# A change to a kernel

A Trainium2 kernel in raw Bass. Each change is traced through the code before it is run; then its result is given, and at the end why.

## The inputs

From the reference program:

~~~python
D_MODEL = 1024
BATCH = 1
SEQ = 256
DEPTH = 2
DEC_BATCH = 8
DEC_SEQ = 4
PAST_LEN = 1024
PAGE_SIZE = 128
HEAD_DIM = 64
ROT_DIM = HEAD_DIM // 4
ROPE_THETA = 500000.0
NORM_EPS = 1e-6
SCALE = HEAD_DIM ** -0.5
NEG_INF = -1e30
TINY = 1e-30
FORCE = 1e9
DIL_PATTERNS = ((128, 1), (512, 4), (2048, 16))
N_DIL = len(DIL_PATTERNS)
A_HEADS = 8
A_KV = 2
A_REP = A_HEADS // A_KV
A_WIDTH = A_HEADS * HEAD_DIM
A_QBLOCK = 128
B_WIDTH = D_MODEL // 2
CONV_W = 3
C_HEADS = 8
C_KV = 2
C_REP = C_HEADS // C_KV
C_WIDTH = C_HEADS * HEAD_DIM
CMP_LEN = 32
CMP_STRIDE = 16
CMP_HIDDEN = 2 * HEAD_DIM
SLC_BLOCK = 64
SLC_TOP = 16
WIN_C = 512
BAND = 128
C_QBLOCK = 64
N_NSA_ROWS = 4
N_BRANCH = 3
IN_NAMES = tuple(n for n, _ in IN_SPLITS)
IN_OFFSETS = tuple(int(v) for v in np.cumsum([w for _, w in IN_SPLITS])[:-1])
N_IN = sum(w for _, w in IN_SPLITS)
kernel_name = 'hybrid_dilated_conv_nsa_decoder_step'
~~~

The reference program's inputs, by name, type and shape:

~~~text
x_prompt: float32 [1, 256, 1024]
x_sample: float32 [8, 4, 1024]
cache_dil1_kv: float32 [2, 8, 128, 2, 2, 64]
cache_dil4_kv: float32 [2, 8, 512, 2, 2, 64]
cache_dil16_kv: float32 [2, 8, 1024, 2, 2, 64]
cache_win_kv: float32 [2, 8, 512, 2, 2, 64]
state_conv: float32 [2, 8, 2, 512]
cache_nsa_kv: float32 [2, 80, 128, 4, 2, 64]
page_table: int32 [8, 8]
norm_g: float32 [2, 1024]
w_in: float32 [2, 1024, 9752]
conv_w: float32 [2, 3, 512]
cmp_pe_k: float32 [2, 32, 64]
cmp_pe_v: float32 [2, 32, 64]
cmp_wk1: float32 [2, 2048, 128]
cmp_wk2: float32 [2, 128, 64]
cmp_wv1: float32 [2, 2048, 128]
cmp_wv2: float32 [2, 128, 64]
w_up_a: float32 [2, 512, 1024]
w_up_b: float32 [2, 512, 1024]
w_up_c: float32 [2, 512, 1024]
w_out: float32 [2, 1024, 1024]
final_norm_g: float32 [1024]
~~~

## The kernel

This version passes the check below. Parts that the changes do not touch are left out, as marked.

~~~python
import concourse.bass as bass
from concourse import mybir
import collections
import itertools
import numpy as np
FP32 = mybir.dt.float32
BF16 = mybir.dt.bfloat16
I32 = mybir.dt.int32
R32 = mybir.dt.float32r
ALU = mybir.AluOpType
ACT = mybir.ActivationFunctionType
AX = mybir.AxisListType
P = 128
D_MODEL = 1024
KT = D_MODEL // P
DEPTH = 2
SEQ = 256
REQ = 8
NEW = 4
NS = REQ * NEW
T = SEQ + NS
# ... lines 22 to 28 stand in the diff
HD = 64
HALF_ROT = 8
THETA = 500000.0
KV = 2
REP = 4
# ... lines 34 to 43 left out
NCS = (PAST - CMP_LEN) // CMP_STRIDE + 1
# ... lines 45 to 49 left out
RB = REQ // HB
PARTS = (P, P, NS)
TOK0 = (0, P, 2 * P)
G_TOK = 7
KEYED = ("d1", "d4", "d16", "win", "slc")
NK = len(KEYED)
VW = NK * P
VCOL = {n: P * i for i, n in enumerate(KEYED)}
A_TYPES = ("d1", "d4", "d16")
STEP = 4
CLASS = SEQ // STEP
# ... lines 61 to 63 left out
TILES = [("k", t) for t in KEYED] + [("cmp", 0), ("cmp", 1)] + [("q", t, r) for t in range(4) for r in range(REP)] + \
        [("v", t) for t in KEYED]
V_SLC = TILES.index(("v", "slc"))
V_FIRST, K_SLC = TILES.index(("v", "d1")), TILES.index(("k", "slc"))
# ... lines 68 to 81 left out
    at, out = 0, {}
# ... lines 83 to 87 left out
    layer = 0
def of_layer(key, layer):
    return (Now.layer if layer is None else layer, key)
class Signal:
    def __init__(self, nc, name, keys, by=1):
        self.sem, self.by, self.name = nc.alloc_semaphore(name), by, name
        self.place = {k: i + 1 for i, k in enumerate(keys)}
        assert len(self.place) == len(keys), name
        self.raised = 0
    def inc(self, key, layer=None):
        self.raised += 1
        assert self.place[of_layer(key, layer)] == self.raised, (self.name, key)
        return self.sem, self.by
    def at(self, key, layer=None):
        return self.sem, self.by * self.place[of_layer(key, layer)]
class Ring:
# ... lines 104 to 110 left out
        self.slot, self.nth, self.fills, self.last = {}, {}, {}, {}
# ... lines 112 to 120 left out
    def buf(self, key, layer=None):
        return self.slot[of_layer(key, layer)]
    def fill(self, key, layer=None):
        return self.full[self.buf(key, layer)], self.by
    def is_full(self, key, layer=None):
        return self.full[self.buf(key, layer)], self.by * self.fills[of_layer(key, layer)]
    def release(self, key):
        k = of_layer(key, None)
        assert k not in self.released, k
        self.released.add(k)
        return self.free[self.slot[k]], 1
    def is_free(self, key):
        return self.free[self.buf(key)], self.nth[of_layer(key, None)] - 1
    def is_used(self, key, layer=None):
        return self.free[self.buf(key, layer)], self.nth[of_layer(key, layer)]
# ... lines 136 to 140 left out
def by_class(z):
    lead = " ".join("pqr"[0:len(z.shape) - 1])
    return z.rearrange(f"{lead} (m c) -> {lead} c m", c=STEP)
# ... lines 144 to 158 left out
def steps(layer):
# ... lines 160 to 162 left out
    def of_tile(kind, n):
        return (kind, ("tok", n // 4) if n < len(TILES) else ("feat", 0), n % 4)
    def tile_splits(*places):
        return [of_tile(kind, n) for n in places for kind in ("round", "split")]
    for i in range(len(TILES)):
        out.append(("proj", i))
        if i == 0:
# ... lines 170 to 172 left out
            else:
                out += [of_tile("split", 3), ("root",), ("rots",)]
        elif i < 4:
            out += tile_splits(*({1: (4,), 2: (5, 6), 3: (7,)}, {1: (4, 5), 2: (6,), 3: (7,)})[layer][i])
        else:
            last_low = [("nlow", KT - 1)] if NORM_AT.get(i - 2) == KT - 1 else []
# ... lines 179 to 185 stand in the diff
                out.append((kind, NORM_AT[z]))
        if i in ROPE_AT:
            out.append(("rope",) + ROPE_AT[i])
        if i == TILES.index(("cmp", 1)):
            out.append(("pairs",))
    units, feats = prompt_units(), list(FEATS)
    out += [("vturn", 1), ("vturn", 2), ("gc",), ("score", units[0]), ("vturn", 3), ("vturn", 0)]
# ... lines 193 to 196 left out
    def ahead(kind):
        return [(kind, ("feat", n // 4), n % 4) for n in itertools.islice(coming[kind], 1)]
    pieces = [(hb, kind, bp, lh) for hb in range(HB) for kind in range(2) for bp in range(2) for lh in range(2)]
# ... lines 200 to 206 stand in the diff
        if i:
            out.append(("score", u))
        out += {14: [("pv", units[12])], 15: [("pv", units[13])]}.get(i, [])
# ... lines 210 to 212 left out
        out += [("exp", u)] + next_feat() + second("round") + late + [("scale", u)] + second("split") + [("gct",)] * (i == 0)
        out += {5: [("pvs", "A", 0)], 9: [("pvs", "A", 1)], 13: [("pvs", "C", 0)]}.get(i, [])
        out += blocks.get((i, 0), [])
# ... lines 216 to 219 left out
        out += blocks.get((i, 1), [])
# ... lines 221 to 282 left out
    for layer in range(DEPTH):
# ... lines 284 to 291 left out
def trunk_program(nc, a, o):
    ALL = program_steps()
    STEPS = [s for layer, s in ALL if layer == 0]
    LAYERS = range(DEPTH)
# ... lines 296 to 312 left out
    ident = sb("ident", [P, P])
# ... lines 314 to 336 left out
    v_prompt = kvp[:, 0:2 * VW].rearrange("p (t n) -> p t n", t=2)
    v_new, v_stack = kvp[0:NS, 3968:3968 + VW], kvp[0:3 * NS, 3968:3968 + P]
    v_padded = kvp[:, 3968 + VCOL["win"]:3968 + VW]
# ... lines 340 to 346 left out
    g_hid, g_hidp, g_hidt = [old[:, 2820 + 64 * i:2820 + 64 * i + 2 * KV * NCP] for i in range(3)]
    w_gc = sb("w_gc", [P, KT, 32])
    gct = sb("gct", [P, 3, 24])
# ... lines 350 to 360 stand in the diff
    qTC = sb("qTC", [P, REP, SEQ])
    kT = sb("kT", [P, NK, SEQ])
    ktf = kT[:, :, :].rearrange("p t n -> p (t n)")
    kcr, kct = ktf[:, 0:256], ktf[:, 256:512]
    kTn = sb("kTn", [P, NK, NS])
# ... lines 366 to 373 left out
    PT = sb("PT", [P, 2, 768])
    swapped = PT[:, :, :].rearrange("p s n -> p (s n)")[:, 0:REP * T].rearrange("p (r n) -> p r n", r=REP)
    short_r, PT_r = rounded("short", [P, 3072]), rounded("PT", [P, WT, T])
    oT_high = [short_r[:, WT * T * i:WT * T * (i + 1)].rearrange("p (k n) -> p k n", k=WT) for i in range(2)] + \
        [PT_r[:, :, :]]
    xg_high = short_r[:, 0:KT * T].rearrange("p (k n) -> p k n", k=KT)
    xg_low = rounded("kvp", [P, 4608])[:, 0:KT * T].rearrange("p (k n) -> p k n", k=KT)
# ... lines 381 to 386 stand in the diff
    oT_low = [rounded(f"oT_{m}", [P, WT, T]) for m in "abc"]
    long_r, qTC_r = rounded("long", [P, 14, T]), rounded("qTC", [P, 2, T])
# ... lines 389 to 401 left out
    ysb = old[:, 1874:1874 + n_ext]
    ustate = sb("ustate", [P, WT, 2 + REQ * 2])
    ustart = sb("ustart", [P, WT, REQ, 2])
    conv_w = sb("conv_w", [P, WT, 3])
    tanh = sb("tanh", [P, 4, T])
    prod = sb("prod", [P, T])
    page_high = [qTC_high[:, :], rounded("tanh", [P, 4 * T], "_pages")[:, 0:1024]]
    raw_k = [oT[1][:, 0:4, :], prod[:, :].unsqueeze(1)]
    w2 = sb("w2", [P, 2, HD])
    pe_c = sb("pe_c", [P, 2, 16])
# ... lines 412 to 415 left out
    def col(at, n=1):
        return small[:, at:at + n]
    rn, eps = col(0, 3), col(3)
    rn_class, rn_tile = col(44, STEP), col(48, 2)
# ... lines 420 to 430 left out
    least, which, hitv, dropv = col(173), col(174), col(176, 16), col(192, 16)
    sgt = sb("sgt", [P, HB, 3, HEADS])
    ps = [nc.alloc_psum_tensor(f"bank{i}", [P, 512], FP32) for i in range(8)]
# ... lines 434 to 436 left out
    for layer, s in ALL:
# ... lines 438 to 460 left out
    PJ = Ring(nc, "proj_bank", pj_keys, 2)
    TR = Ring(nc, "turn_bank", tr_keys, 2)
# ... lines 463 to 465 left out
    pj = lambda k: ps[PJ.buf(k)]
    tr = lambda k: ps[2 + TR.buf(k)]
# ... lines 468 to 545 left out
        hb, kind, bp, lh = piece
# ... lines 547 to 549 left out
    def piece_rows(z, piece):
        _, _, bp, lh = piece
        rows = z[:, 2048 * bp:2048 * (bp + 1)].rearrange("p (m n) -> p m n", m=16)
# ... lines 553 to 557 left out
    sig = lambda name, keys, by=1: Signal(nc, name, layered(keys), by)
# ... lines 559 to 564 left out
    inverted = Signal(nc, "norm_factor_ready", all_of("root"))
# ... lines 566 to 590 left out
    zeroed = sig("blocks_zeroed", ["all"])
    kc_done = sig("kc_roped", ["p", 0, 1])
    cexpd = sig("cmp_probs_ready", [0, 1])
    smaxed = sig("row_max_ready", [s[1:] for s in of("sexp")])
    sexpd = sig("row_probs_ready", [s[1:] for s in of("sexp")])
    cnormed = sig("cmp_probs_normed", [0, 1])
    so_done = sig("rows_out_ready", of("soA", "soC"))
    b_ready = sig("mixer_b_ready", list(range(WT)))
    o_rounded = sig("outputs_rounded", list(range(3)))
    merged = sig("merged", [s[1:] for s in of("up") if s[2]])
    pv_done = sig("values_weighted", [s for s in of("pv", "pvs", "spv") if s[-1] not in FILLS_BANK + ("slc1",) and s[0:2] != ("pvs", "A")])
    dchain = nc.alloc_semaphore("dve_link")
    stored, stored_new = nc.alloc_semaphore("prompt_stored"), nc.alloc_semaphore("new_stored")
    copied = nc.alloc_semaphore("caches_copied")
# ... lines 605 to 612 stand in the diff
    x_stored, x_back = nc.alloc_semaphore("x_stored"), nc.alloc_semaphore("x_back")
    set_up, y_ready, y_out = [nc.alloc_semaphore(n) for n in ("set_up", "y_ready", "y_out")]
    tanhs = [s for s in STEPS if s[0] == "gate" or (s[0] == "feat" and s[1][0] == "z")]
    tanh_slot = {s: i % 4 for i, s in enumerate(tanhs)}
# ... lines 617 to 620 left out
        before = tanhs[i - 4]
# ... lines 622 to 639 left out
        before = PTR.before(key)
        return pt_used(*before) if before else (None, 0)
    def big_used(layer, key):
        kind = key[0]
# ... lines 644 to 655 left out
        kind, which, hb, h = key
# ... lines 657 to 684 left out
    def load_pages(queue, key, z, numbers):
        kind, which, hb, h = key
# ... lines 687 to 694 left out
        for i in page_share(key, z):
            b, g = divmod(i, PAGES)
            src = a["pool"][Now.layer, bass.ds(numbers[hb][i], 1), :, which + 2 * (kind == "slc"), :]
            queue.dma_start(pgb(key)[:, b, g, :], src.rearrange("a p n -> (a p) n")).then_inc(*PG[z].fill(key))
    with nc.Block() as block:
        @block.sync
        def _(sp):
# ... lines 702 to 724 left out
            for layer in LAYERS:
# ... lines 726 to 734 left out
                for key in loads:
# ... lines 736 to 746 left out
                    if key == ("gate", 0, 0):
                        sp.wait_ge(*pages_used(layer, ("slc", 0, 0, 1)))
                    elif key == ("gate", 0, 2):
                        sp.wait_ge(*pages_used(layer, ("slc", 0, 1, 1)))
# ... lines 751 to 780 left out
                    else:
                        sp.dma_start(dst, src).then_inc(*ring_of(key).fill(key))
# ... lines 783 to 785 left out
                    if key == ("feat", 5):
                        sp.wait_ge(*SC.is_full(("score", ("A", 1, REP - 1), KV - 1)))
                        sp.dma_start(long[:, :], a["w1"][layer]).then_inc(*w1_in.inc("all"))
# ... lines 789 to 800 left out
        def _(pool):
# ... lines 802 to 805 left out
            def store(dst, src, done=stored_new):
                pool.dma_start(dst, src).then_inc(done, 16)
                return 1
            n_stores, n_new = 0, 0
            for layer, s in ALL:
                Now.layer = layer
                k = s[0]
                if (layer, s) == (1, ("root",)):
                    pool.wait_ge(*PJ.is_used(("down", 1, 3), 0))
                    pool.dma_start(x_kept, x[:, :, :]).then_inc(x_stored, 16)
                elif s == ("rope", "k", 0, 1):
# ... lines 817 to 822 stand in the diff
                elif s == ("vturn", 0):
# ... lines 824 to 830 stand in the diff
                    nk = P * (u[1] + 1)
                    pool.wait_ge(*weighed.at(u))
                    for z in range(2):
# ... lines 834 to 837 left out
                elif k == "pages":
                    if s[1] == 1:
                        pool.wait_ge(*u_state.at("all"))
                        n_new += store(o["conv_state_out"][layer], ustate[:, :, :])
                    for page_key in page_keys[2 * s[1]:2 * s[1] + 2] if s[1] < 2 else page_keys[4:]:
                        load_pages(pool, page_key, 0, numbers)
            assert n_stores == PROMPT_STORES * DEPTH and n_new == NEW_STORES * DEPTH
            pool.wait_ge(stored, 16 * n_stores)
            pool.wait_ge(stored_new, 16 * n_new)
        @block.tensor
        def _(pe):
            mm = nc.tensor.matmul
# ... lines 850 to 861 left out
            def transposes(key, parts):
                wait(pe, TR.is_free(key))
                for i, (out, in_) in enumerate(parts):
                    n = in_.shape[0]
                    last = nc.tensor.transpose(out, in_, ident[0:n, 0:n])
                last.then_inc(*TR.fill(key))
            for layer, s in ALL:
                Now.layer = layer
                k = s[0]
                if k == "root":
                    pe.wait_ge(set_up, 8)
                    wait(pe, TR.is_free(s))
                    if layer < DEPTH:
                        pe.wait_ge(*summed.at(("square", KT - 1)))
                        mm(tr(s)[:, 0:T], ones[:, :], total[:, 0:T], start=True, stop=True).then_inc(*TR.fill(s))
                        continue
                    pe.wait_ge(*summed.at(("square", KT - 2)))
                    for n, part in enumerate((total, squared_x[(KT - 1) % 2])):
                        if n:
                            pe.wait_ge(*squared.at(("square", KT - 1)))
                        for tt in range(3):
                            last = mm(tr(s)[:, tt:tt + 1], part[:, P * tt:P * (tt + 1)], ones[:, 0:1],
                                      start=(n == 0 and tt == 0), stop=(n == 1), skip_group_check=True)
                    last.then_inc(*TR.fill(s))
# ... lines 886 to 899 stand in the diff
                    for tt, n in enumerate(PARTS):
                        last = mm(tr(s)[:, P * tt:P * tt + n], rn[:, tt:tt + 1].to_broadcast([P, P]), ident[:, 0:n],
                                  start=True, stop=True, skip_group_check=True)
                    last.then_inc(*TR.fill(s))
                elif k == "proj":
# ... lines 905 to 907 left out
                    if (layer, s[1]) == (0, 0):
# ... lines 909 to 918 left out
                        last.then_inc(*PJ.fill(s))
                        continue
                    precise(pj(s)[:, 0:T], lambda c: (wh[:, c, :], wl[:, c, :]),
                            lambda c: (xg_high[:, c, :], xg_low[:, c, :]), KT, ("tok", g), q4,
                            lambda c: x_split.at(("start", c))).then_inc(*PJ.fill(s))
                elif k == "gc":
                    wait(pe, PJ.is_free(s))
                    pe.wait_ge(*gc_scaled.at("all"))
                    for c in range(2):
                        for j in range(4):
                            last = mm(pj(s)[32 * j:32 * (j + 1), 0:T], w_gc[:, 2 * j + c, :], x[:, 2 * j + c, :],
                                      start=(c == 0), stop=(c == 1), skip_group_check=True)
                    last.then_inc(*PJ.fill(s))
                elif k == "gct":
# ... lines 933 to 936 left out
                    for tt in range(3):
                        last = mm(tr(s)[:, 32 * tt:32 * tt + 24], gcT_padded[:, P * tt:P * (tt + 1)],
                                  group_sum[:, :], start=True, stop=True, skip_group_check=True)
                    last.then_inc(*TR.fill(s))
                elif k == "vturn":
                    j = s[1]
# ... lines 943 to 958 stand in the diff
                    wait(pe, PJ.is_free(s))
                    if i == 0:
# ... lines 961 to 963 left out
                    precise(pj(s)[:, 0:T], lambda c: (wh[:, c, :], wl[:, c, :]),
                            lambda c: (xnT_high[:, c, :], xnT_low[:, c, :]), KT, item, q4).then_inc(*PJ.fill(s))
                elif k == "score":
# ... lines 967 to 974 left out
                    if br == "A":
                        for t in range(3):
                            for h in range(2):
                                mine = slice(P * qt + CLASS * h, P * qt + CLASS * (h + 1))
                                cols = slice(SEQ + CLASS * (t - 1), SEQ + CLASS * t) if t else slice(0, SEQ)
                                for g, rows in enumerate(head_rows):
# ... lines 981 to 983 left out
                                    if (t, h) == (2, 1):
                                        last.then_inc(*SC.fill(s + (g,)))
                        continue
                    for i, t in enumerate(unit_types(u)):
                        for g, rows in enumerate(head_rows):
                            last = mm(sc(s + (g,))[:, i * nk:(i + 1) * nk], qTC[rows, r, P * qt:P * (qt + 1)],
                                      kT[rows, KEYED.index(t), 0:nk], start=True, stop=True, skip_group_check=True)
                            if i == 1:
                                last.then_inc(*SC.fill(s + (g,)))
# ... lines 993 to 1000 left out
                elif k == "pvs":
# ... lines 1002 to 1006 left out
                    for i, (t, kb) in enumerate(unit_chunks(last_unit)):
                        for h in range(2 if t == "d4 and d16" else 1):
                            for g in range(KV):
                                rows = slice(HD * g, HD * (g + 1))
                                if t == "d4 and d16":
                                    mine = slice(CLASS * h, CLASS * (h + 1))
# ... lines 1013 to 1015 left out
                                else:
                                    vals = VCOL[t] + HD * g
                                    last = mm(heads[rows, :, :], v_prompt[:, kb, vals:vals + HD],
                                              four_heads[:, KV * i + g, :, :], start=(i == 0), stop=False,
                                              skip_group_check=True)
                    last.then_inc(*(O.fill(okey) if br == "A" else pv_done.inc(s)))
                elif k == "pv":
# ... lines 1023 to 1034 left out
                    last.then_inc(*(O.fill(okey) if u in FILLS_BANK else pv_done.inc(s)))
                elif k == "ghid":
                    pe.wait_ge(*w1_in.at("all"))
                    pe.wait_ge(*paired.at("all"))
# ... lines 1039 to 1045 left out
                    last.then_inc(*PJ.fill(s))
                elif k == "ghidt":
                    pe.wait_ge(*PJ.is_used(("ghid",)))
                    transposes(s, [(tr(s)[:, 0:P], g_rows)])
                elif k == "gkc":
# ... lines 1051 to 1058 left out
                    last.then_inc(*PJ.fill(s))
                elif k == "gates":
                    pe.wait_ge(*TR.is_used(("gct",)))
                    wait(pe, PJ.is_free(s))
                    for hb in range(HB):
                        last = mm(pj(s)[:, 32 * hb:32 * hb + 24], pick[:, hb, :], gct[:, 2, :], start=True, stop=True,
                                  skip_group_check=True)
                    last.then_inc(*PJ.fill(s))
                elif k == "cscore":
# ... lines 1068 to 1071 left out
                    mm(sc(s)[:, 0:256], identb[:, :], masks[:, m0:m1], start=True, stop=False,
                       skip_group_check=True)
# ... lines 1074 to 1077 left out
                    last.then_inc(*SC.fill(s))
# ... lines 1079 to 1082 left out
                elif k == "cpv":
# ... lines 1084 to 1092 left out
                    if qt == 0:
                        last.then_inc(*O.fill(okey))
                elif k == "hid":
# ... lines 1096 to 1112 left out
                    last.then_inc(*(PJ.fill(key) if lh else half_done.inc(s[1:])))
                elif k == "kc":
# ... lines 1115 to 1119 left out
                    last.then_inc(*TR.fill(s))
                elif k == "vc":
# ... lines 1122 to 1128 left out
                    last.then_inc(*PJ.fill(s))
                elif k == "sscore":
# ... lines 1131 to 1135 left out
                    elif what == "win":
                        pe.wait_ge(*BIG.is_full(("win", hb)))
# ... lines 1138 to 1162 left out
                    else:
                        z = int(what[-1])
                        for pg in PG:
                            for h in range(2):
                                pe.wait_ge(*pg.is_full(("slc", 0, hb, h)))
# ... lines 1168 to 1170 left out
                    last.then_inc(*SC.fill(s))
# ... lines 1172 to 1175 left out
                elif k == "imp":
# ... lines 1177 to 1179 left out
                    mm(pj(s)[:, 0:NBLK + 1], PTc[hb][:, :], overlap[:, :], start=True, stop=True)\
                        .then_inc(*PJ.fill(s))
                elif k == "impsum":
# ... lines 1183 to 1185 left out
                    mm(bank_for(s)[:, 0:NBLK + 1], same_q[:, :], impt, start=True, stop=True).then_inc(*ring_for(s).fill(s))
# ... lines 1187 to 1196 left out
                elif k == "spv":
# ... lines 1198 to 1203 left out
                    if what in ("d4", "mix"):
# ... lines 1205 to 1207 left out
                        for c in range(n):
                            for b in range(RB):
                                last = mm(out[32 * b:32 * (b + 1), 0:P], pt[:, P * c + 32 * b:P * c + 32 * (b + 1)],
# ... lines 1211 to 1217 stand in the diff
                        for c in range(4):
                            for b in range(RB):
                                last = mm(out[32 * b:32 * (b + 1), P:2 * P], pt[:, P * c + 32 * b:P * c + 32 * (b + 1)],
                                          vals[:, b, 4 + c, :], start=False, stop=False, skip_group_check=True)
                    elif what == "cnew":
                        pe.wait_ge(*PJ.is_used(("vc", hb)))
                        mm(out[:, P:2 * P], pt[:, 0:P], v_padded[:, 0:P], start=False, stop=True, skip_group_check=True)
                        mm(out[:, 2 * P:3 * P], pt[:, P:2 * P], v_padded[:, P:2 * P], start=False, stop=False,
                           skip_group_check=True)
                        for b in range(RB):
                            rows = slice(64 * (b % 2), 64 * (b % 2) + NCS)
                            last = mm(out[32 * b:32 * (b + 1), 3 * P:4 * P], PTc[hb][rows, 32 * b:32 * (b + 1)],
                                      vcs[hb][rows, P * (b // 2):P * (b // 2 + 1)], start=False, stop=True,
                                      skip_group_check=True)
                    else:
                        z = int(what[-1])
                        for pg in PG:
                            for h in range(2):
                                pe.wait_ge(*pg.is_full(("slc", 1, hb, h)))
# ... lines 1237 to 1242 left out
                    last.then_inc(*(O.fill(okey) if what == "slc1" else pv_done.inc(s)))
# ... lines 1244 to 1247 left out
                elif k == "gate":
# ... lines 1249 to 1251 left out
                    precise(pj(s)[:, 0:T], lambda c: (wh[:, c, :], wl[:, c, :]),
                            lambda c: (xnT_high[:, c, :], xnT_low[:, c, :]), KT, ("gate", fh, i), q4)\
                        .then_inc(*PJ.fill(s))
                elif k == "up":
# ... lines 1256 to 1259 left out
                    precise(pj(s)[:, 0:T], lambda c: (wh[:, c, :], wl[:, c, :]),
                            lambda c: (oT_high[i][:, c, :], oT_low[i][:, c, :]), WT, ("up", fh, i), q4)\
                        .then_inc(*PJ.fill(s))
                elif k == "down":
# ... lines 1264 to 1266 left out
                    precise(pj(s)[:, 0:T], lambda c: (wh[:, c, :], wl[:, c, :]),
                            lambda c: (m_high[c], m_low[c]), KT, ("down", nh), q4,
                            lambda c: merged.at((c // 4, 2, c % 4))).then_inc(*PJ.fill(s))
        @block.scalar
        def _(act):
# ... lines 1272 to 1274 left out
            for layer, s in ALL:
                Now.layer = layer
                k = s[0]
                if k == "start":
# ... lines 1279 to 1287 left out
                    f(xg_high[:, i, :] if layer < DEPTH else xg[:, i, :], x[:, i, :], ACT.Identity,
                      scale=gT[:, layer, i:i + 1]).then_inc(*x_rounded.inc(s))
# ... lines 1290 to 1296 left out
                elif k == "root":
                    act.wait_ge(*TR.is_full(s))
                    dst, src = (rnB, tr(s)[:, 0:T]) if layer < DEPTH else (rn, tr(s)[:, 0:3])
# ... lines 1300 to 1311 stand in the diff
                elif k == "proj" and TILES[s[1]][0] != "cmp":
                    i = s[1]
                    act.wait_ge(*PJ.is_full(s))
                    kind = TILES[i][0]
# ... lines 1316 to 1327 stand in the diff
                    act.wait_ge(*TR.is_full(s))
# ... lines 1329 to 1337 stand in the diff
                            factors = [rn_tile[:, j - 1:j], rn_class[:, 2 * j - 2:2 * j - 1], rn_class[:, 2 * j - 1:2 * j],
                                       rn[:, j - 1:j]]
                            for i, factor in enumerate(factors):
# ... lines 1341 to 1353 stand in the diff
                        act.wait_ge(first_in[q], 16)
                    elif item == FIRST:
                        act.wait_ge(first_half_in[q // 2], 16 * (layer + 1))
# ... lines 1357 to 1365 left out
                    elif item == ("up", 0, 0):
                        act.wait_ge(*(PJ.is_full(("gate", 0, 0, 1)) if q < 2 else pv_done.at(("spv", 1, "cnew"))))
                        if q == 2:
                            act.wait_ge(stored_new, 16 * NEW_STORES * (layer + 1))
# ... lines 1370 to 1379 left out
                elif k == "gc":
                    act.wait_ge(*PJ.is_full(s))
                    f(gcT, pj(s)[:, 0:T], ACT.Copy).then_inc(*PJ.release(s))
                elif k == "gct":
# ... lines 1384 to 1386 left out
                    last.then_inc(*TR.release(s))
                elif k == "feat":
                    kind, kt = s[1:]
                    if kind == "h":
# ... lines 1391 to 1393 left out
                        f(hsb[:, :], pj(s)[:, 0:T], ACT.Copy).then_inc(*PJ.release(s))
# ... lines 1395 to 1415 left out
                elif k == "pturn":
# ... lines 1417 to 1420 left out
                    for j in turns_in(s[1]):
# ... lines 1422 to 1424 left out
                        f(pt_place(u, j), tr(key)[:, 0:cols].rearrange("p (b n) -> p b n", n=P), ACT.Copy)\
                            .then_inc(*TR.release(key))
                elif k == "ghid":
                    act.wait_ge(*PJ.is_full(s))
                    f(g_rows, pj(s)[:, 0:P], ACT.Copy).then_inc(*PJ.release(s))
                elif k == "ghidt":
                    act.wait_ge(*TR.is_used(s))
                    f(g_hidt, g_hidp, ACT.Tanh, scale=0.5).then_inc(*hid_tanh.inc(s))
                elif k == "wround":
                    kind, part = s[1:]
                    if kind == 0:
                        act.wait_ge(*PJ.is_full(("ghid",)))
# ... lines 1437 to 1442 left out
                    f(W1_HIGH[kind][part], long[:, at:at + 1024], ACT.Copy).then_inc(*w1_rounded.inc(s[1:]))
# ... lines 1444 to 1457 left out
                elif k == "htail":
                    key = ("hid",) + s[1:]
                    act.wait_ge(*PJ.is_used(key))
                    f(hidt, hidp, ACT.Tanh, scale=0.5).then_inc(*hid_tanh.inc(key))
                elif k in ("gkc", "kc"):
# ... lines 1463 to 1465 left out
                    if k == "gkc":
                        act.wait_ge(*zeroed.at("all"))
                        blocks = vcz.rearrange("p (g j d) -> p g j d", g=KV, j=REP)
# ... lines 1469 to 1471 left out
                    last.then_inc(*ring_for(s).release(s))
                elif k == "vc":
                    act.wait_ge(*PJ.is_full(s))
                    f(vcs[s[1]], pj(s)[:, 0:2 * P], ACT.Copy, scale=0.5).then_inc(*PJ.release(s))
# ... lines 1476 to 1479 left out
                elif k == "cturn":
                    act.wait_ge(*TR.is_full(s))
                    f(cpt(s[1]), tr(s)[:, 0:256], ACT.Copy).then_inc(*TR.release(s))
                elif k == "sturn":
# ... lines 1484 to 1489 left out
                    f(ptb(s)[0:n, 0:cols], tr(s)[0:n, 0:cols], ACT.Copy).then_inc(*TR.release(s))
                elif k == "osplit":
# ... lines 1492 to 1497 left out
                    f(oT_high[i], oT[i][:, :, :], ACT.Copy).then_inc(*o_rounded.inc(i))
# ... lines 1499 to 1504 left out
                elif k == "cmpt":
# ... lines 1506 to 1508 left out
                    last.then_inc(*TR.release(s))
                elif k == "gate":
                    act.wait_ge(*PJ.is_full(s))
                    act.wait_ge(*tanh_free(s))
                    f(tanh[:, tanh_slot[s], :], pj(s)[:, 0:T], ACT.Tanh, scale=0.5).then_inc(*PJ.release(s))
        @block.vector
        def _(dve):
# ... lines 1516 to 1520 left out
            for rows in PTc:
                v.memset(rows[:, :], 0.0).then_inc(set_up, 1)
# ... lines 1523 to 1546 left out
            for layer, s in ALL:
# ... lines 1548 to 1569 left out
                elif k == "root":
                    dve.wait_ge(*TR.is_used(s))
                    if layer < DEPTH:
                        v.reciprocal(rnB, rnB).then_inc(*inverted.inc(s))
                        dve.wait_ge(*inverted.at(s))
                        continue
                    v.reciprocal(rn, rn).then_inc(*inverted.inc(s))
# ... lines 1577 to 1581 left out
                elif k == "proj" and TILES[s[1]][0] == "cmp":
                    dve.wait_ge(*PJ.is_full(s))
                    v.tensor_tensor(raw_cmp[:, TILES[s[1]][1], :], pj(s)[:, 0:T], rnB, ALU.mult).then_inc(*PJ.release(s))
# ... lines 1585 to 1619 left out
                elif k == "rope":
# ... lines 1621 to 1640 left out
                    else:
# ... lines 1642 to 1646 left out
                        for kv in range(KV):
                            rows = slice(HD * kv, HD * (kv + 1))
# ... lines 1649 to 1653 left out
                elif k == "pairs":
                    for kind in range(2):
                        dve.wait_ge(*PJ.is_used(("proj", TILES.index(("cmp", kind)))))
                    dve.wait_ge(*layer_in.at("all"))
                    v.scalar_tensor_tensor(w_gc[:, :, :], w_gc[:, :, :], 0.5,
                                           gT[:, layer, :].unsqueeze(2).to_broadcast([P, KT, 32]), ALU.mult, ALU.mult)\
                        .then_inc(*gc_scaled.inc("all"))
# ... lines 1661 to 1665 left out
                    last.then_inc(*paired.inc("all"))
                elif k == "feat":
                    kind, kt = s[1:]
                    if kind == "h":
                        if kt == 0:
                            dve.wait_ge(*layer_in.at("all"))
# ... lines 1672 to 1677 left out
                    if kind == "c":
                        dve.wait_ge(*PJ.is_used(("feat", "h", kt)))
                        v.tensor_tensor(uext[:, 2:SEQ + 2], pj(s)[:, 0:SEQ], hsb[:, 0:SEQ], ALU.mult)
                        v.tensor_tensor(un[:, :, 2:6], pj(s)[:, SEQ:T].rearrange("p (b t) -> p b t", t=NEW),
                                        hsb[:, SEQ:T].rearrange("p (b t) -> p b t", t=NEW), ALU.mult)\
                            .then_inc(*PJ.release(s))
# ... lines 1684 to 1692 left out
                        if kt == WT - 1:
                            last.then_inc(*u_state.inc("all"))
                    elif kind == "b":
                        v.tensor_tensor(prod[:, 0:SEQ], pj(s)[:, 0:SEQ], ysb[:, 0:SEQ], ALU.mult)
                        v.tensor_tensor(prod[:, SEQ:T].rearrange("p (b t) -> p b t", t=NEW),
                                        pj(s)[:, SEQ:T].rearrange("p (b t) -> p b t", t=NEW),
                                        conv_window(ysb)[:, :, 0:NEW], ALU.mult).then_inc(*PJ.release(s))
                    elif kind == "zb":
# ... lines 1701 to 1703 left out
                        v.scalar_tensor_tensor(part, tn, 1.0, pj(s)[:, 0:T], ALU.add, ALU.mult).then_inc(*PJ.release(s))
                        dve.wait_ge(*PJ.is_used(s))
                        v.tensor_tensor(part, part, prod[:, :], ALU.mult).then_inc(*b_ready.inc(kt))
                        dve.wait_ge(*b_ready.at(kt))
                    else:
                        dve.wait_ge(*tanh_done.at(s))
                        tn = tanh[:, tanh_slot[s], :]
                        v.scalar_tensor_tensor(oT[0 if kind == "za" else 2][:, kt, :], tn, 1.0, pj(s)[:, 0:T],
                                               ALU.add, ALU.mult).then_inc(*PJ.release(s))
# ... lines 1713 to 1742 left out
                elif k == "scale":
# ... lines 1744 to 1753 left out
                    else:
# ... lines 1755 to 1758 left out
                        gates = gct[:, qt, 8:24].rearrange("p (z g r) -> p z g r", z=2, g=KV)[:, :, :, r]
# ... lines 1760 to 1772 left out
                elif k == "ghidt":
# ... lines 1774 to 1776 left out
                    rows = by_kind(tr(s)[:, 0:P])
# ... lines 1778 to 1818 left out
                elif k in ("gkcr", "kc"):
# ... lines 1820 to 1830 left out
                    if k == "gkcr":
                        for g in range(KV):
                            rows = slice(HD * g, HD * (g + 1))
# ... lines 1834 to 1944 left out
                elif k in ("sgateA", "sgateC"):
# ... lines 1946 to 1948 left out
                    for par in range(2):
                        rows = slice(HD * par, HD * (par + 1))
# ... lines 1951 to 1980 left out
def constants():
# ... lines 1982 to 2034 left out
    for hb in range(HB):
        mine = jn // NEW == RB * hb + rb[:, None]
# ... lines 2037 to 2040 left out
    at, total = mask_at()
# ... lines 2042 to 2061 left out
    at, cols = 0, {}
# ... lines 2063 to 2123 left out
def kernel(**inputs):
# ... lines 2125 to 2150 left out
    def rows(*zs):
# ... lines 2152 to 2164 left out
~~~

## The check

Each version is built for the chip and then run in the instruction-level simulator with its race detector on. The run must end, and the outputs must be finite and agree with the reference within bounds. A version can fail by a data race, a semaphore race, a deadlock, NaN or inf, wrong values, a read of memory that it has not written, or a refusal by the build. The simulator fills memory that was never written with NaN and refuses most reads of bytes that still belong to an earlier tile.

## Change 1, to the kernel above

~~~diff
--- before.py
+++ after.py
@@ -22,7 +22,7 @@
 PROMPT_STORES = 3
 POOL_PAGES = 15
 POOL_PAGES_FIRST = 8
-NEW_STORES = 3
+NEW_STORES = 6
 PAST = 1024
 PAGE = 128
 PAGES = PAST // PAGE
@@ -179,7 +179,7 @@
             out += last_low + tile_splits(*[n for n in (i + 4,) if n < len(TILES) + SPLIT_AHEAD])
         if (layer, i) == (0, 3):
             out += [("root",), ("rots",)]
-        if i == (2 if layer else 5):
+        if i == 12:
             out.append(("rnt",))
         for kind, z in (("nround", i - 1), ("nlow", i - 2), ("norm", i)):
             if z in NORM_AT and (kind, NORM_AT[z]) not in out:
@@ -200,7 +200,7 @@
     begun = iter(pieces)
     begin = lambda: [(kind,) + z for z in itertools.islice(begun, 1) for kind in ("pround", "psplit")]
     w1_split = lambda kind, part: [("wround", kind, part), ("wsplit", kind, part)]
-    blocks = {(1, 1): [("gates",)], (4, 1): [("vstack",)], (10, 0): [("ghid",)],
+    blocks = {(1, 1): [("gates",)], (10, 0): [("ghid",)],
               (11, 0): [("ghidt",)], (12, 0): [("gkc",)], (13, 0): [("cscore", 0)], (14, 0): [("cturn", 0)],
               (14, 1): [("cpv", 0), ("gateC", 0)], (15, 0): [("cscore", 1)] + begin(), (15, 1): begin()}
     for i, u in enumerate(units):
@@ -350,11 +350,11 @@
     oT = [sb(f"oT_{m}", [P, WT, T]) for m in "abc"]
     raw_q = [oT[0], oT[2], oT[1], oT[0]]
     raw_v = oT[2]
-    v_near, v_win = raw_v[:, 0, :], raw_v[:, 3, :]
-    v_far = raw_v[:, 1:3, :].rearrange("p t n -> p (t n)")
-    far_blocks = v_far[:, 0:2 * SEQ].rearrange("p (c t m) -> p t c m", c=STEP, t=2)
-    def new_tokens(i):
-        return v_far[:, 2 * SEQ + NS * (i - 1):2 * SEQ + NS * i] if i in (1, 2) else raw_v[:, i, SEQ:T]
+    v_flat = raw_v[:, :, :].rearrange("p t n -> p (t n)")
+    v_near, v_far = v_flat[:, 0:SEQ], v_flat[:, SEQ:3 * SEQ]
+    v_fresh, v_win = v_flat[:, 3 * SEQ:3 * SEQ + 4 * NS], v_flat[:, 3 * SEQ + 4 * NS:4 * T]
+    near_blocks = v_near.rearrange("p (c m) -> p c m", c=STEP)
+    far_blocks = v_far.rearrange("p (c t m) -> p t c m", c=STEP, t=2)
     qTA = long[:, 0:3 * REP * SEQ].rearrange("p (t r n) -> p t r n", t=3, r=REP)
     w1 = long[:, :].rearrange("p (k l n) -> p k l n", k=2, l=16)
     mT = long[:, 0:KT * T].rearrange("p (k n) -> p k n", k=KT)
@@ -381,6 +381,7 @@
     xg = short[:, 0:KT * T].rearrange("p (k n) -> p k n", k=KT)
     rnB, total = short[:, KT * T:(KT + 1) * T], short[:, (KT + 1) * T:(KT + 1) * T + 3 * P]
     squared_x = [PT[:, i, 0:3 * P] for i in range(2)]
+    rn_rows = PT[:, 0, 0:5 * P]
     rot_n = kvp[:, KT * T:(KT + 2) * T].rearrange("p (z n) -> p z n", z=2)
     gcT_padded = short[:, 2048 + KT * 32:2048 + KT * 32 + 3 * P]
     gcT = gcT_padded[:, 0:T]
@@ -605,8 +606,8 @@
     x_in = [nc.alloc_semaphore(f"x{i}_in") for i in range(KT // 2)]
     first_of_all_in, first_rounded, first_split = (nc.alloc_semaphore("first_half_" + z) for z in ("in", "rounded", "split"))
     first_in = [nc.alloc_semaphore(f"first_weights{q}_in") for q in range(4)]
+    by_row_ready = sig("norm_factor_by_row", ["all"])
     g_in, const_in, late_in = [nc.alloc_semaphore(n) for n in ("norm_g_in", "constants_in", "late_constants_in")]
-    v_stacked = Signal(nc, "new_values_stacked", [(z, "all") for z in LAYERS])
     FIRST = gate_keys[0]
     first_half_in = [nc.alloc_semaphore(f"half_{i}_of_first_gate_in") for i in range(2)]
     x_kept = nc.dram_tensor("x_kept", [P, KT, T], FP32).ap()
@@ -817,6 +818,14 @@
                     pool.wait_ge(*roped.at(("k", 0, 1)))
                     n_stores += store(o["keys_prompt"][layer], kT[:, :, :], stored)
                     n_new += store(o["keys_new"][layer], kTn[:, :, :])
+                elif k == "rnt":
+                    pool.wait_ge(*inverted.at(("root",)))
+                    fresh = rnB[:, SEQ:T].unsqueeze(1).to_broadcast([P, P // NS, NS])
+                    nc.gpsimd.tensor_copy(rn_rows[:, 0:P].rearrange("p (j t) -> p j t", t=NS), fresh)
+                    for c in range(STEP):
+                        one = by_class(rnB[:, 0:SEQ])[:, c, :].unsqueeze(1).to_broadcast([P, 2, CLASS])
+                        last = nc.gpsimd.tensor_copy(rn_rows[:, P * (c + 1):P * (c + 2)].rearrange("p (h m) -> p h m", h=2), one)
+                    last.then_inc(*by_row_ready.inc("all"))
                 elif k == "pairs":
                     pool.wait_ge(*PJ.is_used(("proj", TILES.index(("cmp", 1)))))
                     n_stores += store(o["raw_rows"][layer], raw_cmp, stored)
@@ -824,7 +833,9 @@
                     for j in (3, 0):
                         pool.wait_ge(*TR.is_used(("vturn", j)))
                     n_stores += store(o["values_prompt"][layer], v_prompt, stored)
-                    n_new += store(o["values_new"][layer], v_new)
+                    for i in range(len(A_TYPES)):
+                        n_new += store(o["values_new"][layer][:, P * i:P * (i + 1)], v_stack[NS * i:NS * (i + 1), :])
+                    n_new += store(o["values_new"][layer][:, VCOL["win"]:VW], v_new[:, VCOL["win"]:VW])
                 elif k == "scale" and s[1][0] == "C":
                     u = s[1]
                     slot = UNITS.index(u) % 2
@@ -886,14 +897,12 @@
                 elif k == "rnt":
                     pe.wait_ge(*inverted.at(("root",)))
                     pe.wait_ge(const_in, 16 * len(CONSTS))
-                    ordered = by_class(rnB[0:1, 0:SEQ])
+                    pe.wait_ge(*by_row_ready.at("all"))
+                    rows = [rnB[:, 0:P], rnB[:, P:SEQ]] + [rn_rows[:, P * i:P * (i + 1)] for i in range(STEP + 1)]
                     wait(pe, TR.is_free(s))
-                    for c in range(STEP):
-                        for h in range(2):
-                            mm(tr(s)[CLASS * h:CLASS * (h + 1), 3 + c:4 + c], ordered[:, c, :], ident[0:1, 0:1],
-                               start=True, stop=True, skip_group_check=True)
-                    transposes(s, [(tr(s)[0:PARTS[tt], tt:tt + 1], rnB[0:1, TOK0[tt]:TOK0[tt] + PARTS[tt]])
-                                   for tt in range(3)])
+                    for i, z in enumerate(rows):
+                        last = mm(tr(s)[:, i:i + 1], z, ident[:, 0:1], start=True, stop=True, skip_group_check=True)
+                    last.then_inc(*TR.fill(s))
                 elif k == "spread":
                     pe.wait_ge(*inverted.at(("root",)))
                     wait(pe, TR.is_free(s))
@@ -943,16 +952,13 @@
                     for i in [V_SLC] if j == 0 else range(V_FIRST + 2, V_FIRST + 4):
                         pe.wait_ge(*PJ.is_used(("proj", i)))
                     if j == 0:
-                        transposes(s, [(tr(s)[0:PARTS[tt], P * tt:P * (tt + 1)],
-                                        prod[:, TOK0[tt]:TOK0[tt] + PARTS[tt]]) for tt in range(3)])
+                        transposes(s, [(tr(s)[:, P * tt:P * (tt + 1)], prod[:, t0:t0 + P])
+                                       for tt, t0 in enumerate((0, P, T - P))])
                     else:
-                        if j < 3:
-                            mine, c = slice(P * (j - 1), P * j), 2 * (j - 1)
-                            sources = [v_near[:, mine], v_far[:, P * c:P * (c + 1)], v_far[:, P * (c + 1):P * (c + 2)],
-                                       v_win[:, mine]]
-                        else:
-                            sources = [new_tokens(i) for i in range(4)]
-                        transposes(s, [(tr(s)[0:PARTS[j - 1], P * i:P * (i + 1)], z) for i, z in enumerate(sources)])
+                        mine, c = slice(P * (j - 1), P * j), 2 * (j - 1)
+                        sources = [v_fresh] if j == 3 else \
+                            [v_near[:, mine], v_far[:, P * c:P * (c + 1)], v_far[:, P * (c + 1):P * (c + 2)], v_win[:, mine]]
+                        transposes(s, [(tr(s)[:, P * i:P * (i + 1)], z) for i, z in enumerate(sources)])
                 elif k == "feat":
                     i = FEATS.index(s[1:])
                     item = ("feat", i // 4)
@@ -1211,7 +1217,7 @@
                                           vals[:, b, c0 + c, :], start=(what == "d4" and c == 0), stop=False,
                                           skip_group_check=True)
                     elif what == "anew":
-                        pe.wait_ge(*v_stacked.at("all"))
+                        pe.wait_ge(*TR.is_used(("vturn", 3)))
                         last = mm(out[:, 0:P], pt[0:3 * NS, 0:P], v_stack, start=False, stop=True, skip_group_check=True)
                     elif what == "win":
                         vals = bigb(("win", hb))[:, :].rearrange("p (b c n) -> p b c n", b=RB, c=8)
@@ -1300,12 +1306,12 @@
                     f(dst, src, ACT.Sqrt, bias=eps, scale=1.0 / D_MODEL).then_inc(*TR.release(s))
                 elif k == "rnt":
                     act.wait_ge(*TR.is_full(s))
-                    f(rn[:, 0:2], tr(s)[:, 0:2], ACT.Copy)
+                    f(rn, tr(s)[:, 0:3], ACT.Copy)
                     f(rn_class, tr(s)[:, 3:3 + STEP], ACT.Copy)
                     for h in range(2):
                         rows = slice(CLASS * h, CLASS * (h + 1))
-                        f(rn_tile[rows, :], tr(s)[rows, 3 + h:3 + STEP:2], ACT.Copy)
-                    f(rn[0:NS, 2:3], tr(s)[0:NS, 2:3], ACT.Copy).then_inc(*TR.release(s))
+                        last = f(rn_tile[rows, :], tr(s)[rows, 3 + h:3 + STEP:2], ACT.Copy)
+                    last.then_inc(*TR.release(s))
                 elif k == "nround":
                     act.wait_ge(*normed.at(("norm", s[1])))
                     f(xnT_high[:, s[1], :], xnT[:, s[1], :], ACT.Copy).then_inc(*norm_rounded.inc(s))
@@ -1316,12 +1322,14 @@
                     if TILES[i] in RAW_AFTER:
                         act.wait_ge(*roped.at(RAW_AFTER[TILES[i]]))
                     dst = raw_q[TILES[i][1]][:, TILES[i][2], :] if kind == "q" else raw_k[i // K_SLC][:, i % K_SLC, :] \
-                        if kind == "k" else prod[:, :] if i == V_SLC else raw_v[:, i - V_FIRST, :]
-                    if kind == "v" and TILES[i][1] in A_TYPES:
+                        if kind == "k" else prod[:, :]
+                    if kind == "v" and i != V_SLC:
                         t = i - V_FIRST
-                        classes = far_blocks[:, t - 1, :, :] if t else v_near[:, 0:SEQ].rearrange("p (c m) -> p c m", c=STEP)
-                        f(classes, by_class(pj(s)[:, 0:SEQ]), ACT.Copy)
-                        f(new_tokens(t), pj(s)[:, SEQ:T], ACT.Copy).then_inc(*PJ.release(s))
+                        if TILES[i][1] in A_TYPES:
+                            f(far_blocks[:, t - 1, :, :] if t else near_blocks, by_class(pj(s)[:, 0:SEQ]), ACT.Copy)
+                        else:
+                            f(v_win, pj(s)[:, 0:SEQ], ACT.Copy)
+                        f(v_fresh[:, NS * t:NS * (t + 1)], pj(s)[:, SEQ:T], ACT.Copy).then_inc(*PJ.release(s))
                         continue
                     f(dst, pj(s)[:, 0:T], ACT.Copy, scale=SCALE if kind == "q" else 1.0).then_inc(*PJ.release(s))
                 elif k == "vturn":
@@ -1329,9 +1337,10 @@
                     j = s[1]
                     if j == 0:
                         slc = slice(VCOL["slc"], VCOL["slc"] + P)
-                        for tt, n in enumerate(PARTS):
-                            last = f(v_prompt[:, tt, slc] if tt < 2 else v_new[:, slc], tr(s)[0:n, P * tt:P * (tt + 1)],
-                                     ACT.Identity, scale=rn[0:n, tt:tt + 1])
+                        for tt in range(3):
+                            rows = slice(P - NS, P) if tt == 2 else slice(0, P)
+                            last = f(v_prompt[:, tt, slc] if tt < 2 else v_new[:, slc], tr(s)[rows, P * tt:P * (tt + 1)],
+                                     ACT.Identity, scale=rn[rows, tt:tt + 1])
                         last.then_inc(*TR.release(s))
                     else:
                         if j < 3:
@@ -1341,13 +1350,10 @@
                                 last = f(v_prompt[:, j - 1, P * i:P * (i + 1)], tr(s)[:, P * i:P * (i + 1)], ACT.Identity,
                                          scale=factor)
                         else:
-                            last = f(v_new[:, 0:512], tr(s)[0:NS, :], ACT.Identity, scale=rn[0:NS, 2:3])
+                            f(v_stack, tr(s)[0:3 * NS, 0:P], ACT.Identity, scale=rn[0:3 * NS, 2:3])
+                            last = f(v_new[:, VCOL["win"]:VCOL["win"] + P], tr(s)[3 * NS:P, 0:P], ACT.Identity,
+                                     scale=rn[3 * NS:P, 2:3])
                         last.then_inc(*TR.release(s))
-                elif k == "vstack":
-                    act.wait_ge(*TR.is_used(("vturn", 3)))
-                    for t in range(1, 3):
-                        last = f(v_stack[NS * t:NS * (t + 1), :], v_new[:, P * t:P * (t + 1)], ACT.Copy)
-                    last.then_inc(*v_stacked.inc("all"))
                 elif k == "round":
                     item, q = s[1:]
                     if (layer, item) == (0, ("tok", 0)):
~~~

### Trace

1. Hunks in order.
- `NEW_STORES` goes 3 to 6.
- Step `rnt` moves from i=5 (layer 0) and i=2 (layer 1) to i=12.
- Step `vstack` is dropped.
- `raw_v` (oT[2]) is re-cut into near, far, fresh and win.
- `rn_rows` is a new view of PT slot 0, columns 0:640.
- Signal `by_row_ready` is added and `v_stacked` removed.
- Pool gains five copies at `rnt` and stores `values_new` in four pieces.
- PE `rnt` becomes seven N=1 matmuls.
- PE `vturn` 0 and 3 transpose full 128 columns.
- `anew` waits on the turn ring.
- ACT `rnt`, `proj` and `vturn` follow the new layouts.

2. Store count. Per layer: `keys_new` 1, three `v_stack` stores, one win/slc store, `conv_state_out` 1. That is 6, so `n_new == NEW_STORES * DEPTH` gives 12 == 12. The ACT wait of `16 * NEW_STORES * (layer + 1)` is 96, then 192. Each equals all increments possible by the end of that layer, so a partial mix cannot meet it if the next layer's stores come later. `keys_new` of layer 1 needs rope of layer 1, which follows layer 0's up and down. Closed.

3. Cut of `raw_v`. 4T = 1152. near is 0:256, far 256:768, fresh 768:896, win 896:1152. These are disjoint and complete. `far_blocks` has 4·2·64 = 512 elements and `near_blocks` 4·64 = 256. Tiles d1, d4, d16 and win give t = 0..3, and fresh columns 32t:32t+32 are all written by t=3. Does `vturn` 3 read them only afterwards? PE waits `PJ.is_used` for V_FIRST+2 and V_FIRST+3. ACT releases in queue order and is strict FIFO, so t=0 and t=1 are covered too.

4. Does the wider d1 write (now also 768:800) hit q1's raw data? It did not touch row 2 before. The guard is `act.wait_ge(*roped.at(RAW_AFTER[TILES[i]]))`. The table is left out. A rope handles the REP tiles of one `raw_q` together as `swapped` with r=4, so a wait before d1 that is enough for row 0 would cover row 2. This part rests on the unseen table.

5. `vturn` 3 by number. The input is [128,128], so output row 32t+n is new token n of type t. `v_stack` takes rows 0:96, which is d1, d4, d16 in the order `anew` wants (`pt[0:3 * NS]`). Win takes rows 96:128 into `v_new` columns 384:512, partitions 0:32. Input starts at 96 and output at 0, both quadrant starts. The scale is `rn[3 * NS:P, 2:3]`, on the input's partitions. PSUM is read by ACT, which is legal.

6. `vturn` 0: t0 = 0, 128 and T-P = 160. In the third block rows 96:128 are tokens 256..287, and ACT takes `slice(P - NS, P)`. `rn[96:128, 2]` must hold those tokens' factors; see step 8. The d4 and d16 columns of `v_new` (128:384, rows 0:32) are no longer written. Printed readers are `v_padded` from column 384, `v_stack`, and the stores. The win/slc store takes 384:640 and the others come from `v_stack`. Nobody printed reads the unwritten part.

7. `anew` ordering. It now waits `TR.is_used(("vturn", 3))`, raised by the last ACT copy, after the `v_stack` copy on the same FIFO engine. Pool's stores wait for vturn 3 and 0. No printed wait on `v_stacked` remains. Overwrite of rows 32:96 of `v_stack` in layer 1 comes after layer 0's `anew`, since layer 1's projections follow layer 0's down. Whether those bytes hold something else between vturn 3 and the old (4,1) position is not in the printed lines; rows 0:32 of the same columns were already written at vturn 3.

8. `rnt` arithmetic. `rnB` has equal rows, from the ones matmul. `mm(tr(s)[:, i:i+1], z, ident[:, 0:1])` yields z[0, m] at partition m. i=0,1 are tokens 0..255. i=2 is `rn_rows[:, 0:P]`, the new tokens repeated four times, so rows 0:96 and 96:128 both suit steps 5 and 6. i=3..6 is class c with row 64h+m = rn[4m+c], as before. i ends at 6 and ACT reads columns 0:3, 3:7, and 3+h by 2 for `rn_tile`. Seven `start=True` writes share a bank: the Trainium skill's PSUM page says first_mm clears bits and not data, and no column accumulates, so all survive.

9. Pool copies. SBUF only, legal. They wait on `inverted`; the class copy is [128,2,64] from a step-4 view. Only the last increments. Each Q7 core serves its own partitions in order and the copies do not read each other, so completion of the last covers the earlier ones. `sig` is defined before `by_row_ready`, and `Now.layer` is set in Pool's loop. PE waits `by_row_ready.at("all")`.

10. Deadlock? Pool's `rnt` depends on DVE's reciprocal. Earlier Pool steps in the layer wait on `roped` k and on proj 6; those lie before proj 12 if the step is earlier. Pool follows step order, so no cycle shows. PE and ACT take the turn ring in the same order. The first reader of `rn` is `vturn`, after 28 tiles, so i=12 is early enough.

11. Lifetime of `rnB` (short 2304:2592). `gcT` overlays it, but is written at `gc` after PE passed `rnt`, and PE's `by_row_ready` wait covers Pool's reads.

12. PT. `rn_rows` overlays `swapped` (0:1152 of PT), which rope uses, and `squared_x`. Squares are consumed before `inverted`. `oT_high[2]` is consumed by layer 0's up, before down. Does a rope run beside `rn_rows`? The rope body and `ROPE_AT` are left out. Pool passed `roped.at(("k", 0, 1))` if that step precedes i=12; then k's use is closed.

13. Rope q0 afterwards: what keeps DVE off PT until PE has read? No DVE wait was added. Split of tile i+4 follows proj i; the opening schedule in layer 0 is 4 after 1; 5,6 after 2; 7 after 3. Under that, DVE's split of tile 17 at i=13 needs proj 13 finished, which PE runs after `rnt`, and matmuls complete in order. A rope at i≥13 is then ordered. A rope of q0 at 11 or 12 would race. q0 is complete at i=10 and needed free only by i=19, so both placements are possible; the choice of 12 in both layers fits a gap between k and q0.

14. Weighing. Counts, layouts, factors and waits of the printed lines agree. The riskiest new access is Pool's write to PT slot 0 with PE's read of it. It is closed by Pool's earlier `roped` wait and by the split-after-projection order, both partly unseen. If the version fails, a race on PT is the first candidate. The forecast is a pass.

Verdict before the run: it passes the check (chance of passing: 70 in 100).

### Result

The version failed with a data race.

~~~text
RaceCondition: Single-core race (core 0)
WRITE(PT_91) without proper synchronization with prior op READ(PT_91) which is DVE instruction #80, but this WRITE is only synchronized with DVE instructions through #65.
Prior Instruction I-14276 : DVE TensorTensor wait:S[dve_link]>=11 out=[dt.float32@long_78_set+512:[[4096, 128], [1, 512]]] in=[dt.float32@oT_a_82_set+576:[[1152, 128], [288, 2], [1, 4], [4, 64]], dt.float32@PT_91_set:[[1536, 128], [288, 2], [1, 4], [4, 64]]] op=AluOpType.add 
Current Instruction I-2494 :  PL TensorCopy wait:S[norm_factor_ready]>=1 out=[dt.float32@PT_91_set:[[1536, 128], [1, 128]]] in=[dt.float32@short_90_set+2560:[[3072, 128], [0, 4], [1, 32]]] 
~~~

## Trying a fix

Step 13 found it: q0's rope. DVE #80 reads `swapped` for `qTA` columns 512:1024 from PT; Pool's `rn_rows` copy waits only `norm_factor_ready`, covering DVE through #65. `rn_rows` needs storage no rope uses: `tanh`, 1152 columns, which no printed line uses between root and `rnt`.

~~~diff
--- before.py
+++ after.py
@@ -382,5 +382,4 @@
     rnB, total = short[:, KT * T:(KT + 1) * T], short[:, (KT + 1) * T:(KT + 1) * T + 3 * P]
     squared_x = [PT[:, i, 0:3 * P] for i in range(2)]
-    rn_rows = PT[:, 0, 0:5 * P]
     rot_n = kvp[:, KT * T:(KT + 2) * T].rearrange("p (z n) -> p z n", z=2)
     gcT_padded = short[:, 2048 + KT * 32:2048 + KT * 32 + 3 * P]
@@ -406,4 +405,5 @@
     conv_w = sb("conv_w", [P, WT, 3])
     tanh = sb("tanh", [P, 4, T])
+    rn_rows = tanh[:, :, :].rearrange("p s n -> p (s n)")[:, 0:5 * P]
     prod = sb("prod", [P, T])
     page_high = [qTC_high[:, :], rounded("tanh", [P, 4 * T], "_pages")[:, 0:1024]]
~~~

The 640 columns fit in 1152 and leave PT to the ropes. Layer 0's gate and page uses precede layer 1's `inverted`; later tanh writes on ACT follow its wait for `rnt`'s bank. No memory or wait is added. The remaining risks are a left-out use of `tanh` during projections and a second fault in the re-cut value tiles that the first race hid. A pass is likely. Chance of passing: 77 in 100.

The patched version passed the check.

The pass confirms that `tanh` can hold `rn_rows` and that no second fault shows in the check; the patched version was not run on a chip. It cures the race and gives up no part of the change. "needs storage no rope uses" is too strong: waits both ways around PT would also order it. The message does not show that `norm_factor_ready` is the wait that covers DVE through #65: an earlier Pool wait, such as the one for k's rope, may be. That no left-out line uses `tanh` or its `_pages` alias between root and `rnt` is not printed; only the pass in the simulator bears it out.

## Why change 1 failed

The deciding rule, from the Trainium skill's architecture page: engines run separate streams, and only semaphores order them. Before the change `rnt` needed no scratch: PE read `rnB` directly after `inverted`, so `rnt` made no Pool write into a rope's buffer. On a chip the overwrite could spoil roped queries; not run.

The trace in hindsight. Steps 13 and 14 went wrong. Step 12 rightly saw the overlay on `swapped` and left open whether a rope runs beside `rn_rows`; `pool.wait_ge(*roped.at(("k", 0, 1)))` closes only k's use. Step 13 looked for what keeps DVE off PT until PE has read, and named no wait that keeps Pool off PT until an earlier DVE rope has read. Its split-after-projection order protects only ropes behind `rnt`. It wrote that a rope of q0 at 11 or 12 would race, then assumed that 12 had been chosen to fit a gap. Step 14 called the access closed on that, though it ranked a PT race as first candidate.

Step 4 had a false premise, that a rope handles the REP tiles of one `raw_q` together: the add in the message takes only rows 2 and 3 of `raw_q[0]`, with rows 0 and 1 of `swapped`, so a wait that is enough for row 0 need not cover row 2. The recorded race does not rest on that point.

The printed code showed the risk. q tile 0 is tiles 7 to 10, `if i == 12` puts `rnt` behind them, `swapped` has `r=REP`, and Pool's `rnt` waits only on `inverted`, with no wait for any q rope. A gap in the list of steps orders nothing across engines. The patched version has no such overlay on PT.

To carry over. When a new write on another engine borrows an existing scratch buffer, name the waits, direct or through a chain, that put it after the earlier reads and writes of those bytes, as well as those that hold back the next writer until the new data has been read. A position in a shared step list is no such wait between engines.
